# Two-layer trunk: relative attention with S5, then forget-gated attention

A Trainium2 kernel in Tile, and a series of changes to it. Each change is traced through the code, then its result is given.

Weights stream through `next_w`, which loads raw tiles on the sync queue and splits each into a high part (Scalar) and a remainder (Vector); `project` sums three matmuls per block into PSUM tiles of `ps_acc`. Layer 0 computes an S5 state-space branch, with its tables and chunk states in the pools `s5` and `s5b`, beside a 16-head attention masked in blocks of 64, then gates both and adds the output projection to `x`. Layer 1 runs 16 causal heads whose bias comes from cumulative log forget gates, and the final norm scales the sum before the stores to `out`. Tile generates the semaphores from the accesses of each tile. A slot shared under one tag passes to the next tile after the last reader of the previous one.

## The inputs

The reference program's inputs, by name, type and shape:

~~~text
x: float32 [1, 256, 2048]
norm_even_g: float32 [1, 2048]
w_in_even: float32 [1, 2048, 6144]
rel_bias: float32 [1, 16, 257]
s5_lambda_re: float32 [1, 64, 64]
s5_lambda_im: float32 [1, 64, 64]
s5_log_dt: float32 [1, 64]
s5_b_re: float32 [1, 64, 64, 16]
s5_b_im: float32 [1, 64, 64, 16]
s5_c_re: float32 [1, 64, 16, 64]
s5_c_im: float32 [1, 64, 16, 64]
s5_d: float32 [1, 64, 16]
w_glu: float32 [1, 1024, 1024]
b_glu: float32 [1, 1024]
w_out_even: float32 [1, 2048, 2048]
norm_odd_g: float32 [1, 2048]
w_in_odd: float32 [1, 2048, 8208]
b_forget: float32 [1, 16]
w_out_odd: float32 [1, 2048, 2048]
final_norm_g: float32 [2048]
~~~

## The kernel

This version passes the check below.

~~~python
import math
from contextlib import ExitStack
import concourse.bass as bass
import concourse.tile as tile
from concourse import mybir
from concourse._compat import with_exitstack
from concourse.masks import make_identity
F32 = mybir.dt.float32
F32R = mybir.dt.float32r
AF = mybir.ActivationFunctionType
ALU = mybir.AluOpType
AX = mybir.AxisListType
PSUM = bass.MemoryType.PSUM
DRAM = bass.MemoryType.DRAM
P = 128
L = 256
D = 2048
NT = 512
CK = 2
EPS = 1e-6
NEG = -1.0e30
LOWEST = -3.0e38
AH, AD = 16, 64
CH, CD = 16, 128
G, GC, PS5 = 64, 16, 64
TC, NCH = 8, 32
NGQ = 16
TWO_PI_1 = 6.28125
TWO_PI_2 = 0.0019340515136719
TWO_PI_3 = 2.0 * math.pi - TWO_PI_1 - TWO_PI_2
LN2_1 = 0.693359375
LN2_2 = math.log(2.0) - LN2_1
MAGIC = 12582912.0
PI_F = 3.1415925
@with_exitstack
def trunk(ctx: ExitStack, tc: tile.TileContext, a, out: bass.AP):
    nc = tc.nc
    const = ctx.enter_context(tc.tile_pool(name="const", bufs=1))
    wp = ctx.enter_context(tc.tile_pool(name="wp", bufs=3))
    actp = ctx.enter_context(tc.tile_pool(name="actp", bufs=1))
    dram = ctx.enter_context(tc.tile_pool(name="dram", bufs=1, space=DRAM))
    ps_acc = ctx.enter_context(tc.tile_pool(name="ps_acc", bufs=3, space=PSUM))
    ps_tr = ctx.enter_context(tc.tile_pool(name="ps_tr", bufs=3, space=PSUM))
    ps_sc = ctx.enter_context(tc.tile_pool(name="ps_sc", bufs=2, space=PSUM))
    warm = const.tile([P, 1], F32, name="warm")
    nc.vector.memset(warm, 0.0)
    nc.scalar.activation(warm, warm, AF.Exp)
    gE = const.tile([P, 16], F32, name="gE")
    nc.sync.dma_start(gE, a["gE"])
    xin = a["x"].rearrange("(t p) d -> p t d", p=P)
    ident = const.tile([P, P], F32, name="ident")
    make_identity(nc, ident)
    gO = const.tile([P, 16], F32, name="gO")
    nc.gpsimd.dma_start(gO, a["gO"])
    mhalf = const.tile([P, 2], F32, name="mhalf")
    nc.gpsimd.memset(mhalf, -0.5)
    def rstd_of(parts, name, n=2):
        ms, r, c = (const.tile([P, n], F32, name=f"{w}_{name}") for w in ("ms", "rs", "rc"))
        nc.vector.tensor_reduce(ms, parts, axis=AX.X, op=ALU.add)
        nc.vector.tensor_scalar(ms, ms, 1.0 / D, EPS, op0=ALU.mult, op1=ALU.add)
        nc.gpsimd.tensor_tensor(r, ms, mhalf[:, 0:n], op=ALU.pow)
        nc.vector.tensor_tensor(c, r, r, op=ALU.mult)
        nc.vector.tensor_tensor(c, c, ms, op=ALU.mult)
        nc.vector.tensor_scalar(c, c, -0.5, 1.5, op0=ALU.mult, op1=ALU.add)
        nc.vector.tensor_tensor(r, r, c, op=ALU.mult)
        return r
    def vexp(pool, dst, src, n, key):
        V = nc.vector
        xc, kf, r, p_ = (pool.tile([P, n], F32, name=f"ve{i}_{key}", tag=f"ve{i}", bufs=1) for i in range(4))
        ki = pool.tile([P, n], mybir.dt.int32, name=f"vei_{key}", tag="vei", bufs=1)
        V.tensor_scalar(xc, src, 89.0, -90.0, op0=ALU.min, op1=ALU.max)
        V.tensor_scalar(kf, xc, 1.0 / math.log(2.0), MAGIC, op0=ALU.mult, op1=ALU.add)
        V.tensor_scalar(kf, kf, MAGIC, -127.0, op0=ALU.subtract, op1=ALU.max)
        V.scalar_tensor_tensor(r, kf, -LN2_1, xc, op0=ALU.mult, op1=ALU.add)
        V.scalar_tensor_tensor(r, kf, -LN2_2, r, op0=ALU.mult, op1=ALU.add)
        V.tensor_scalar(kf, kf, 127.0, None, op0=ALU.add)
        V.tensor_copy(ki, kf)
        V.tensor_scalar(ki, ki, 23, None, op0=ALU.logical_shift_left)
        V.tensor_scalar(p_, r, 1.0 / 5040.0, None, op0=ALU.mult)
        for c in (1.0 / 720.0, 1.0 / 120.0, 1.0 / 24.0, 1.0 / 6.0, 0.5, 1.0):
            V.scalar_tensor_tensor(p_, p_, c, r, op0=ALU.add, op1=ALU.mult)
        V.scalar_tensor_tensor(dst, p_, 1.0, ki.bitcast(F32), op0=ALU.add, op1=ALU.mult)
    def split_T(src, c, g, dh, dl, name):
        for half in range(2):
            pt = ps_tr.tile([P, 2, L], F32, name=f"pt_{name}_{c}_{half}", tag="tr")
            for kk in range(2):
                kb = c * 4 + half * 2 + kk
                for t in range(2):
                    nc.tensor.transpose(pt[:, kk, t * P:(t + 1) * P],
                                        src[:, t, kb * P:(kb + 1) * P], ident)
            for kk in range(2):
                kb = c * 4 + half * 2 + kk
                nc.scalar.activation(dh[:, kb, :], pt[:, kk, :], AF.Copy, scale=g[:, kb:kb + 1])
                nc.vector.scalar_tensor_tensor(dl[:, kb, :], pt[:, kk, :], g[:, kb:kb + 1],
                                               dh[:, kb, :].bitcast(F32), op0=ALU.mult, op1=ALU.subtract)
    wpos = [0]
    def next_w(split=None, dst=None):
        i = wpos[0]
        wpos[0] += 1
        raw = wp.tile([P, CK * NT], F32, name=f"wr_{i}", tag="wr", bufs=4)
        if dst:
            wh, wl = dst
        else:
            wh = wp.tile([P, CK * NT], F32R, name=f"wh_{i}", tag="wh", bufs=3)
            wl = wp.tile([P, CK * NT], F32R, name=f"wl_{i}", tag="wl", bufs=3)
        step = NT if split else CK * NT
        for o in range(0, CK * NT, step):
            c = slice(o, o + step)
            nc.sync.dma_start(raw[:, c], a["w"][i][:, c])
            if split:
                split(o // NT)
            nc.scalar.activation(wh[:, c], raw[:, c], AF.Copy)
            nc.vector.tensor_tensor(wl[:, c], raw[:, c], wh[:, c].bitcast(F32), op=ALU.subtract)
        return wh, wl
    def project(ah, al, nkb, name, ready=None, by_token=False):
        acc = [ps_acc.tile([P, NT], F32, name=f"acc_{name}_{t}", tag="acc") for t in range(2)]
        def block(kb, wh, wl, t):
            c = slice(kb % CK * NT, (kb % CK + 1) * NT)
            sh, sl = ah[:, kb, t * P:(t + 1) * P], al[:, kb, t * P:(t + 1) * P]
            nc.tensor.matmul(acc[t], sh, wh[:, c], start=kb == 0, stop=False)
            nc.tensor.matmul(acc[t], sh, wl[:, c], start=False, stop=False)
            nc.tensor.matmul(acc[t], sl, wh[:, c], start=False, stop=kb == nkb - 1)
        if by_token:
            for t in range(2):
                for kb in range(nkb):
                    block(kb, *ready[kb // CK], t)
        else:
            for kc in range(nkb // CK):
                wh, wl = ready[kc] if ready else next_w()
                for kb in range(kc * CK, (kc + 1) * CK):
                    for t in range(2):
                        block(kb, wh, wl, t)
        return acc
    xTh = actp.tile([P, 16, L], F32R, name="xTh", tag="ah")
    xTl = actp.tile([P, 16, L], F32R, name="xTl", tag="al")
    l0 = ctx.enter_context(ExitStack())
    l0p = l0.enter_context(tc.tile_pool(name="l0p", bufs=1))
    s5bx, s5ax = ExitStack(), ExitStack()
    s5b = s5bx.enter_context(tc.tile_pool(name="s5b", bufs=1, side="right", reuse_waits="tile"))
    s5 = s5ax.enter_context(tc.tile_pool(name="s5", bufs=1, side="right", reuse_waits="tile"))
    xt = s5b.tile([P, 2, D], F32, name="xt", tag="X")
    xr = [s5b.tile([P, 8, L], F32, name=f"xTr_{c}", tag=t_) for c, t_ in enumerate(("un", "uT"))]
    pre = []
    def x_block(kb):
        src = xr[kb // 8][:, kb % 8, :]
        nc.scalar.activation(xTh[:, kb, :], src, AF.Copy, scale=gE[:, kb:kb + 1])
        nc.vector.scalar_tensor_tensor(xTl[:, kb, :], src, gE[:, kb:kb + 1],
                                       xTh[:, kb, :].bitcast(F32), op0=ALU.mult, op1=ALU.subtract)
    for k0, k1 in ((0, 2), (2, 4), (4, 8), (8, 12), (12, 16)):
        nc.sync.dma_start(xr[k0 // 8][:, k0 % 8:k0 % 8 + k1 - k0, :], a["xT"][:, k0:k1, :])
        if k0 == 0:
            pre.append(next_w(split=x_block))
            continue
        for kb in range(k0, k1):
            x_block(kb)
        pre.append(next_w())
        if k0 != 2:
            pre.append(next_w())
    r0 = r0q = None
    def rms0(xt):
        parts = const.tile([P, 2, 1], F32, name="ssp0")
        for t in range(2):
            nc.scalar.activation(xt[:, t, :], xt[:, t, :], AF.Square, accum_out=parts[:, t, :])
        r = rstd_of(parts, "0")
        rq = const.tile([P, 2], F32, name="r0q")
        nc.vector.tensor_scalar(rq, r, 1.0 / math.sqrt(AD), None, op0=ALU.mult)
        return r, rq
    u_d = dram.tile([L, G * GC], F32, name="u_d")
    y_d = dram.tile([L, G * GC], F32, name="y_d")
    k_d = dram.tile([NGQ, P, 2 * TC * GC], F32, name="k_d")
    m_d = dram.tile([8, P, 8, TC * GC], F32, name="m_d")
    uts = []
    for n in range(2):
        if n == 1:
            pre = [next_w() for _ in range(3)]
            for t in range(2):
                tc.keep_in_program_order(nc.sync.dma_start(xt[:, t, :], xin[:, t, :]))
                pre += [next_w() for _ in range(2)]
            r0, r0q = rms0(xt)
            pre.append(next_w())
            for t in range(2):
                nc.vector.tensor_scalar(uts[t], uts[t], r0[:, t:t + 1], None, op0=ALU.mult)
                nc.sync.dma_start(u_d[t * P:(t + 1) * P, 0:NT], uts[t])
        acc = project(xTh, xTl, 16, f"u{n}", pre)
        for t in range(2):
            ut = s5b.tile([P, NT], F32, name=f"ut_{n}_{t}", tag="ut", bufs=2)
            uts.append(ut)
            if n == 0:
                nc.scalar.copy(ut, acc[t])
            else:
                nc.scalar.activation(ut, acc[t], AF.Copy, scale=r0[:, t:t + 1])
                nc.sync.dma_start(u_d[t * P:(t + 1) * P, NT:], ut)
        if n == 0:
            def sm(name):
                return s5.tile([P, G], F32, name=name, tag="sm_" + name)
            lr, li, dt = sm("lr"), sm("li"), sm("dt")
            for h in range(2):
                nc.gpsimd.dma_start(lr[h * 64:(h + 1) * 64, :], a["s5lr"])
                nc.gpsimd.dma_start(li[h * 64:(h + 1) * 64, :], a["s5li"])
            nc.gpsimd.dma_start(dt, a["s5dt"].to_broadcast([P, G]))
            dcol = s5.tile([P, NGQ], F32, name="dcol")
            nc.gpsimd.dma_start(dcol, a["s5d"])
            sgn = s5.tile([P, 1], F32, name="sgn")
            nc.vector.memset(sgn[0:64, :], -1.0)
            nc.vector.memset(sgn[64:128, :], 1.0)
            nsgn = s5.tile([P, 1], F32, name="nsgn")
            nc.vector.memset(nsgn[0:64, :], 1.0)
            nc.vector.memset(nsgn[64:128, :], -1.0)
            ddiag = s5.tile([P, NGQ, GC], F32, name="ddiag")
            dmask = s5.tile([P, GC], F32, name="dmask")
            for g4 in range(4):
                nc.vector.tensor_copy(dmask[32 * g4:32 * g4 + 32, :],
                                      ident[32 * g4:32 * g4 + 32, 32 * g4:32 * g4 + GC])
            nc.vector.tensor_tensor(ddiag, dmask.unsqueeze(1).to_broadcast([P, NGQ, GC]),
                                    dcol.unsqueeze(2).to_broadcast([P, NGQ, GC]), op=ALU.mult)
            V = nc.vector
            mag, ang, kk_, ra, sn, cn, t0, t1 = (sm(n_) for n_ in ("mag", "ang", "kk", "ra", "sn", "cn", "t0", "t1"))
            vexp(s5, dt, dt, G, "dt")
            V.tensor_tensor(t0, lr, dt, op=ALU.mult)
            vexp(s5, mag, t0, G, "mag")
            V.tensor_tensor(ang, li, dt, op=ALU.mult)
            V.tensor_scalar(kk_, ang, 1.0 / (2.0 * math.pi), MAGIC, op0=ALU.mult, op1=ALU.add)
            V.tensor_scalar(kk_, kk_, MAGIC, None, op0=ALU.subtract)
            V.scalar_tensor_tensor(ra, kk_, -TWO_PI_1, ang, op0=ALU.mult, op1=ALU.add)
            V.scalar_tensor_tensor(ra, kk_, -TWO_PI_2, ra, op0=ALU.mult, op1=ALU.add)
            V.scalar_tensor_tensor(ra, kk_, -TWO_PI_3, ra, op0=ALU.mult, op1=ALU.add)
            V.tensor_scalar(ra, ra, PI_F, -PI_F, op0=ALU.min, op1=ALU.max)
            nc.scalar.activation(sn, ra, AF.Sin)
            V.tensor_scalar(t1, ra, -1.0, None, op0=ALU.mult)
            V.tensor_tensor(t1, t1, ra, op=ALU.max)
            V.tensor_scalar(t1, t1, -1.0, math.pi / 2, op0=ALU.mult, op1=ALU.add)
            nc.scalar.activation(cn, t1, AF.Sin)
            pr = s5.tile([P, 9, G], F32, name="pr")
            pi = s5.tile([P, 9, G], F32, name="pi")
            V.memset(pr[:, 0, :], 1.0)
            V.memset(pi[:, 0, :], 0.0)
            V.tensor_tensor(pr[:, 1, :], mag, cn, op=ALU.mult)
            V.tensor_tensor(pi[:, 1, :], mag, sn, op=ALU.mult)
            tp = s5.tile([P, 4, G], F32, name="tp")
            for lo_, cnt, mul in ((1, 1, 1), (1, 2, 2), (1, 4, 4)):
                dst = slice(mul + 1, mul + 1 + cnt)
                src = slice(lo_, lo_ + cnt)
                mr = pr[:, mul:mul + 1, :].to_broadcast([P, cnt, G])
                mi = pi[:, mul:mul + 1, :].to_broadcast([P, cnt, G])
                V.tensor_tensor(pr[:, dst, :], pr[:, src, :], mr, op=ALU.mult)
                V.tensor_tensor(tp[:, 0:cnt, :], pi[:, src, :], mi, op=ALU.mult)
                V.tensor_tensor(pr[:, dst, :], pr[:, dst, :], tp[:, 0:cnt, :], op=ALU.subtract)
                V.tensor_tensor(pi[:, dst, :], pi[:, src, :], mr, op=ALU.mult)
                V.tensor_tensor(tp[:, 0:cnt, :], pr[:, src, :], mi, op=ALU.mult)
                V.tensor_tensor(pi[:, dst, :], pi[:, dst, :], tp[:, 0:cnt, :], op=ALU.add)
            psg = s5.tile([P, 9, G], F32, name="psg")
            V.tensor_scalar(psg, pi, sgn, None, op0=ALU.mult)
            den, nr, cr, ci, cs, ncs = (s5.tile([P, G], F32, name=n_, tag="sm_" + t_) for n_, t_ in (
                ("den", "mag"), ("nr", "ang"), ("cr", "cr"), ("ci", "ra"), ("cs", "sn"), ("ncs", "cn")))
            V.tensor_tensor(den, lr, lr, op=ALU.mult)
            V.tensor_tensor(t0, li, li, op=ALU.mult)
            V.tensor_tensor(den, den, t0, op=ALU.add)
            V.reciprocal(den, den)
            V.tensor_scalar(nr, pr[:, 1, :], -1.0, None, op0=ALU.add)
            V.tensor_tensor(cr, nr, lr, op=ALU.mult)
            V.tensor_tensor(t0, pi[:, 1, :], li, op=ALU.mult)
            V.tensor_tensor(cr, cr, t0, op=ALU.add)
            V.tensor_tensor(cr, cr, den, op=ALU.mult)
            V.tensor_tensor(ci, pi[:, 1, :], lr, op=ALU.mult)
            V.tensor_tensor(t0, nr, li, op=ALU.mult)
            V.tensor_tensor(ci, ci, t0, op=ALU.subtract)
            V.tensor_tensor(ci, ci, den, op=ALU.mult)
            V.tensor_scalar(cs, ci, sgn, None, op0=ALU.mult)
            V.tensor_scalar(ncs, ci, nsgn, None, op0=ALU.mult)
            e2 = s5b.tile([P, 2, G], F32, name="e2")
            V.tensor_copy(e2[:, 0, :], psg[:, 8, :])
            V.tensor_scalar(e2[:, 1, :], psg[:, 8, :], -1.0, None, op0=ALU.mult)
            e1t = s5b.tile([P, G], F32, name="e1t")
            V.tensor_copy(e1t, pr[:, 8, :])
            m_in = []
            def tables(e):
                s0 = e * 8
                W = nc.gpsimd
                bc = s5.tile([P, 8, 4, GC], F32, name=f"bc_{e}", tag="bc", bufs=2)
                nc.sync.dma_start(bc, a["s5bc"][:, s0:s0 + 8])
                def gb(t_):
                    return t_[:, s0:s0 + 8].unsqueeze(2).to_broadcast([P, 8, GC])
                bb = s5.tile([P, 8, 32], F32, name=f"bb_{e}", tag="bb", bufs=2)
                W.memset(bb, 0.0)
                bw = s5.tile([P, 8, GC], F32, name=f"bw_{e}", tag="bw", bufs=2)
                tt = s5.tile([P, 8, GC], F32, name=f"tt_{e}", tag="tt", bufs=1)
                cc = s5.tile([P, 2, 8, GC], F32, name=f"cc_{e}", tag="cc", bufs=2)
                V.tensor_tensor(bb[:, :, 0:GC], bc[:, :, 0, :], gb(cr), op=ALU.mult)
                V.tensor_tensor(tt, bc[:, :, 1, :], gb(cs), op=ALU.mult)
                V.tensor_tensor(bb[:, :, 0:GC], bb[:, :, 0:GC], tt, op=ALU.add)
                V.tensor_tensor(bw, bc[:, :, 1, :], gb(cr), op=ALU.mult)
                V.tensor_tensor(tt, bc[:, :, 0, :], gb(ncs), op=ALU.mult)
                V.tensor_tensor(bw, bw, tt, op=ALU.add)
                W.tensor_scalar(cc[:, 0], bc[:, :, 2, :], nsgn, None, op0=ALU.mult)
                W.tensor_scalar(cc[:, 1], bc[:, :, 3, :], -1.0, None, op0=ALU.mult)
                def pw(t_, sl):
                    n_ = len(range(9)[sl])
                    return (t_[:, sl, s0:s0 + 8].rearrange("p l s -> p s l").unsqueeze(3)
                            .to_broadcast([P, 8, n_, GC]))
                w1 = s5.tile([P, 8, TC, GC], F32, name=f"w1_{e}", tag="w1", bufs=2)
                tw = s5.tile([P, 8, 9, GC], F32, name=f"tw_{e}", tag="tw", bufs=1)
                rev = slice(7, None, -1)
                bbb = bb[:, :, 0:GC].unsqueeze(2).to_broadcast([P, 8, TC, GC])
                bwb = bw.unsqueeze(2).to_broadcast([P, 8, TC, GC])
                V.tensor_tensor(w1, pw(pr, rev), bbb, op=ALU.mult)
                V.tensor_tensor(tw[:, :, 0:8, :], pw(psg, rev), bwb, op=ALU.mult)
                V.tensor_tensor(w1, w1, tw[:, :, 0:8, :], op=ALU.add)
                mx = s5.tile([P, 8, 9, GC], F32, name=f"mx_{e}", tag="mx", bufs=2)
                tm = s5.tile([P, 8, 9, GC], F32, name=f"tm_{e}", tag="tm", bufs=1)
                fwd = slice(0, 9)
                W.tensor_tensor(mx, pw(pr, fwd), cc[:, 0].unsqueeze(2).to_broadcast([P, 8, 9, GC]), op=ALU.mult)
                W.tensor_tensor(tm, pw(pi, fwd), cc[:, 1].unsqueeze(2).to_broadcast([P, 8, 9, GC]), op=ALU.mult)
                W.tensor_tensor(mx, mx, tm, op=ALU.add)
                nc.sync.dma_start(m_d[e], mx[:, :, 1:9, :].rearrange("p s l c -> p s (l c)"))
                mi_ = s5b.tile([P, 8, P], F32, name=f"min_{e}", tag="min", bufs=4)
                for q in range(2):
                    pm = ps_tr.tile([P, 4, P], F32, name=f"pm_{e}_{q}", tag="tr")
                    for k in range(4):
                        nc.tensor.transpose(pm[:, k, :], w1[:, q * 4 + k].rearrange("p l c -> p (l c)"), ident)
                    nc.scalar.copy(mi_[:, q * 4:q * 4 + 4, :], pm)
                m_in.append(mi_)
                pk = ps_sc.tile([P, 2, P], F32, name=f"pk_{e}", tag="sc")
                for k in range(2):
                    for g4 in range(4):
                        s_ = k * 4 + g4
                        nc.tensor.matmul(pk[32 * g4:32 * g4 + 32, k, :], bb[:, s_, :],
                                         mx[:, s_, 0:8, :].rearrange("p l c -> p (l c)"),
                                         start=True, stop=True, tile_position=(0, 32 * g4))
                ks = s5.tile([P, 2, 2 * P], F32, name=f"ks_{e}", tag="ks", bufs=1)
                nc.gpsimd.memset(ks[:, :, 0:P], 0.0)
                nc.scalar.copy(ks[:, :, P + GC:], pk[:, :, GC:])
                V.tensor_tensor(ks[:, :, P:P + GC], pk[:, :, 0:GC], ddiag[:, e * 2:e * 2 + 2, :], op=ALU.add)
                nc.sync.dma_start(k_d[e * 2:e * 2 + 2].rearrange("q p w -> p q w"), ks)
            NE_EARLY = 3
            for e in range(NE_EARLY):
                tables(e)
    un = s5b.tile([P, TC, G * GC // 4], F32, name="un", tag="un")
    for g4 in range(4):
        nc.sync.dma_start(un[32 * g4:32 * g4 + 32],
                            u_d[:, g4 * 256:(g4 + 1) * 256].rearrange("(n j) f -> n j f", j=TC))
    uT = s5b.tile([P, NGQ, P], F32, name="uT")
    for b in range(4):
        un4 = s5b.tile([P, 4, TC, GC], F32, name=f"un4_{b}", tag="un4", bufs=1)
        nc.scalar.copy(un4, un[:, :, b * 64:(b + 1) * 64].rearrange("p j (k c) -> p k j c", c=GC))
        pu = ps_tr.tile([P, 4, P], F32, name=f"pu_{b}", tag="tr")
        for k in range(4):
            nc.tensor.transpose(pu[:, k, :], un4[:, k].rearrange("p j c -> p (j c)"), ident)
        nc.scalar.copy(uT[:, b * 4:b * 4 + 4, :], pu)
    X = s5b.tile([P, 2, G, NCH + 1], F32, name="X")
    nc.gpsimd.memset(X[:, :, :, 0:1], 0.0)
    for e in range(8):
        if e >= NE_EARLY:
            tables(e)
        pv = ps_sc.tile([P, 2, P], F32, name=f"pv_{e}", tag="sc")
        for k in range(2):
            for g4 in range(4):
                nc.tensor.matmul(pv[32 * g4:32 * g4 + 32, k, :], uT[:, e * 2 + k, 32 * g4:32 * g4 + 32],
                                 m_in[e][:, k * 4 + g4, :], start=True, stop=True, tile_position=(0, 32 * g4))
        vs = s5b.tile([P, 2, 2, P], F32, name=f"vs_{e}", tag="vs", bufs=2)
        nc.scalar.copy(vs[:, 0], pv)
        nc.vector.tensor_copy(vs[:, 1, :, 0:64], pv[:, :, 64:128])
        nc.vector.tensor_copy(vs[:, 1, :, 64:128], pv[:, :, 0:64])
        pt = ps_tr.tile([P, 2, 2, P], F32, name=f"pvt_{e}", tag="tr")
        for w in range(2):
            for k in range(2):
                nc.tensor.transpose(pt[:, w, k, :], vs[:, w, k, :], ident)
        for w in range(2):
            nc.scalar.copy(X[:, w, e * 8:e * 8 + 8, 1:],
                           pt[:, w].rearrange("p k (g n) -> p (k g) n", n=NCH))
    s5ax.close()
    e1 = e1t.unsqueeze(1).to_broadcast([P, 2, G])
    st1 = s5b.tile([P, 2, G], F32, name="st1")
    st2 = s5b.tile([P, 2, G], F32, name="st2")
    for n in range(1, NCH - 1):
        cur = X[:, :, :, n]
        V.tensor_tensor(st2, e2, X[:, ::-1, :, n], op=ALU.mult)
        V.tensor_tensor(st1, e1, cur, op=ALU.mult)
        V.tensor_tensor(st2, st2, X[:, :, :, n + 1], op=ALU.add)
        V.tensor_tensor(X[:, :, :, n + 1], st1, st2, op=ALU.add)
    zb = l0p.tile([P, 2, 2 * NT], F32, name="zb")
    zaT = l0p.tile([P, 8, L], F32, name="zaT")
    def gate(z_, nm, n):
        acc = project(xTh, xTl, 16, f"{nm}{n}")
        for t in range(2):
            nc.scalar.activation(z_[:, t, n * NT:(n + 1) * NT], acc[t], AF.Silu, scale=r0[:, t:t + 1])
    gate(zb, "zb", 0)
    for n in range(2):
        acc = project(xTh, xTl, 16, f"za{n}")
        for t in range(2):
            zt = s5b.tile([P, NT], F32, name=f"za_{n}_{t}", tag="ut", bufs=2)
            nc.scalar.activation(zt, acc[t], AF.Silu, scale=r0[:, t:t + 1])
            pz = ps_tr.tile([P, 4, P], F32, name=f"pz_{n}_{t}", tag="tr")
            for k in range(4):
                nc.tensor.transpose(pz[:, k, :], zt[:, k * P:(k + 1) * P], ident)
            nc.scalar.copy(zaT[:, n * 4:n * 4 + 4, t * P:(t + 1) * P], pz)
    at = l0.enter_context(tc.tile_pool(name="at", bufs=2, reuse_waits="tile"))
    yTh = at.tile([P, 8, L], F32R, name="yTh", bufs=1)
    yTl = at.tile([P, 8, L], F32R, name="yTl", bufs=1)
    def scores(qT, kT, rows, keys):
        pscs = [ps_sc.tile([P, 3, P], F32, name=f"psc_{key}", tag="sc") for key in keys]
        for psc, r in zip(pscs, rows):
            nc.tensor.matmul(psc[:, 0, :], qT[r, 0:P], kT[r, 0:P], start=True, stop=True)
        for psc, r in zip(pscs, rows):
            nc.tensor.matmul(psc[:, 1:3, :], qT[r, P:L], kT[r, 0:L], start=True, stop=True)
        return pscs
    def probs(pool, psc, bias0, bias1, key, scaled=False):
        lg = pool.tile([P, 3, P], F32, name=f"lg_{key}", tag="lg")
        mx_ = pool.tile([P, 2], F32, name=f"mx_{key}", tag="mxs", bufs=3)
        nc.vector.tensor_tensor_reduce(lg[:, 0, :], psc[:, 0, :], bias0, 1.0, LOWEST,
                                       ALU.add, ALU.max, mx_[:, 0:1])
        nc.vector.tensor_tensor_reduce(lg[:, 1:3, :], psc[:, 1:3, :], bias1, 1.0, LOWEST,
                                       ALU.add, ALU.max, mx_[:, 1:2])
        nm = pool.tile([P, 2], F32, name=f"nm_{key}", tag="nms", bufs=3)
        nc.vector.tensor_scalar(nm, mx_, -1.0, None, op0=ALU.mult)
        sm_ = pool.tile([P, 2], F32, name=f"sm_{key}", tag="sms", bufs=3)
        nc.scalar.activation(lg[:, 0, :], lg[:, 0, :], AF.Exp, bias=nm[:, 0:1], accum_out=sm_[:, 0:1])
        nc.scalar.activation(lg[:, 1:3, :], lg[:, 1:3, :], AF.Exp, bias=nm[:, 1:2], accum_out=sm_[:, 1:2])
        rs = pool.tile([P, 2], F32, name=f"rs_{key}", tag="rss", bufs=10)
        nc.vector.reciprocal(rs, sm_)
        if scaled:
            nc.vector.tensor_scalar(lg[:, 0, :], lg[:, 0, :], rs[:, 0:1], None, op0=ALU.mult)
            nc.vector.tensor_scalar(lg[:, 1:3, :], lg[:, 1:3, :], rs[:, 1:2], None, op0=ALU.mult)
        pp = ps_tr.tile([P, 3, P], F32, name=f"pp_{key}", tag="tr")
        for b in range(3):
            nc.tensor.transpose(pp[:, b, :], lg[:, b, :], ident)
        pT = pool.tile([P, 3, P], F32, name=f"pT_{key}", tag="pT", bufs=5)
        nc.vector.tensor_copy(pT, pp)
        return pT, rs
    def out_T(o_, w, dh, dl, kb, key):
        po = ps_tr.tile([P, L], F32, name=f"po_{key}", tag="tr")
        for t in range(2):
            nc.tensor.transpose(po[:, t * P:(t + 1) * P], o_[:, t, :], ident)
        nc.scalar.copy(dh[:, kb, :], po)
        nc.vector.tensor_tensor(dl[:, kb, :], po, dh[:, kb, :].bitcast(F32), op=ALU.subtract)
    def s5_final():
        yn = s5b.tile([P, TC, 256], F32, name="yn", tag="un")
        for e in range(8):
            tt_ = s5b.tile([P, 8, P], F32, name=f"T_{e}", tag="min", bufs=4)
            for j in range(TC):
                (nc.gpsimd if j % 8 >= 5 else nc.sync).dma_start(
                    tt_[j * GC:(j + 1) * GC],
                    k_d[e * 2:e * 2 + 2, :, P - GC * j:2 * P - GC * j]
                    .rearrange("k (g c) w -> c (k g) w", c=32)[0:GC])
            mo = s5b.tile([P, 8, P], F32, name=f"mo_{e}", tag="min", bufs=4)
            nc.sync.dma_start(mo, m_d[e])
            py = ps_sc.tile([P, 2, TC, GC], F32, name=f"py_{e}", tag="sc")
            for k in range(2):
                gq = e * 2 + k
                for g4 in range(4):
                    sl = slice(32 * g4, 32 * g4 + 32)
                    nc.tensor.matmul(py[sl, k], uT[:, gq, sl], tt_[:, k * 4 + g4, :],
                                     start=True, stop=False, tile_position=(0, 32 * g4))
                for g4 in range(4):
                    sl = slice(32 * g4, 32 * g4 + 32)
                    nc.tensor.matmul(py[sl, k], X[:, 0, gq * 4 + g4, 0:NCH], mo[:, k * 4 + g4, :],
                                     start=False, stop=True, tile_position=(0, 32 * g4))
            nc.scalar.activation(
                yn[:, :, e * 32:(e + 1) * 32].rearrange("p i (k c) -> p k i c", c=GC), py, AF.Gelu_apprx_tanh)
        for g4 in range(4):
            nc.sync.dma_start(y_d[:, g4 * 256:(g4 + 1) * 256].rearrange("(n j) f -> n j f", j=TC),
                                yn[32 * g4:32 * g4 + 32])
        for hh in range(2):
            for ih in range(2):
                py = ps_tr.tile([P, 4, P], F32, name=f"pyt_{hh}_{ih}", tag="tr")
                for k in range(4):
                    nc.tensor.transpose(py[:, k, :], yn[:, ih * 4 + k, hh * P:(hh + 1) * P], ident)
                src = py.rearrange("p i (g n) -> p g n i", n=NCH)
                def dst(t_):
                    return (t_.rearrange("p (g h) (n i) -> p h g n i", h=2, i=TC)
                            [:, hh, :, :, ih * 4:ih * 4 + 4])
                nc.scalar.copy(dst(yTh), src)
                nc.vector.tensor_tensor(dst(yTl), src, dst(yTh).bitcast(F32), op=ALU.subtract)
    rbx = a["rbx"]
    for hf in range(2):
        q = at.tile([P, 2, NT], F32, name=f"q_{hf}", tag="qk")
        acc = project(xTh, xTl, 16, f"q{hf}")
        for t in range(2):
            nc.scalar.activation(q[:, t, :], acc[t], AF.Copy, scale=r0q[:, t:t + 1])
        k = at.tile([P, 2, NT], F32, name=f"k_{hf}", tag="qk")
        acc = project(xTh, xTl, 16, f"k{hf}")
        for t in range(2):
            nc.scalar.activation(k[:, t, :], acc[t], AF.Copy, scale=r0[:, t:t + 1])
        work = []
        for hp in range(4):
            pqk = ps_tr.tile([P, 2, L], F32, name=f"pqk_{hf}_{hp}", tag="tr")
            for w, src in ((0, q), (1, k)):
                for t in range(2):
                    nc.tensor.transpose(pqk[:, w, t * P:(t + 1) * P], src[:, t, hp * P:(hp + 1) * P], ident)
            qkT = at.tile([P, 2, L], F32, name=f"qkT_{hf}_{hp}", tag="qkT")
            nc.scalar.copy(qkT, pqk)
            bt = at.tile([P, 2, L], F32, name=f"bt_{hf}_{hp}", tag="bt")
            h0 = hf * 8 + hp * 2
            nc.sync.dma_start(bt, bass.AP(rbx.tensor, rbx.offset + h0 * 384, [[1, P], [384, 2], [1, L]]))
            nc.gpsimd.memset(bt[0:64, :, 0:64], NEG)
            pscs = scores(qkT[:, 0, :], qkT[:, 1, :], [slice(0, 64), slice(64, 128)], [f"a{h0}", f"a{h0 + 1}"])
            for hh in range(2):
                work.append(probs(at, pscs[hh], bt[:, hh, P - 1::-1], bt[:, hh, ::-1], f"a{h0 + hh}", scaled=True))
        if hf == 0:
            s5_final()
            s5bx.close()
            res = ctx.enter_context(tc.tile_pool(name="res", bufs=1, side="right", reuse_waits="tile"))
            x = res.tile([P, 2, D], F32, name="xr")
            catx = l0.enter_context(tc.tile_pool(name="catx", bufs=1, side="right", reuse_waits="tile"))
            cTh = catx.tile([P, 16, L], F32R, name="cTh")
            cTl = catx.tile([P, 16, L], F32R, name="cTl")
        v = at.tile([P, 2, NT], F32, name=f"v_{hf}", tag="v", bufs=1)
        acc = project(xTh, xTl, 16, f"v{hf}")
        for t in range(2):
            nc.scalar.activation(v[:, t, :], acc[t], AF.Copy, scale=r0[:, t:t + 1])
        for hp in range(4):
            kb = hf * 4 + hp
            po = ps_sc.tile([P, L], F32, name=f"poa_{hf}_{hp}", tag="sc")
            for b in range(2):
                for hh in range(2):
                    pT = work[hp * 2 + hh][0]
                    c = slice(hh * 64, hh * 64 + 64)
                    vc = slice(hp * P + hh * 64, hp * P + hh * 64 + 64)
                    if b == 0:
                        nc.tensor.matmul(po[c, :], v[:, 0, vc], pT[:, 0:2, :], start=True, stop=False,
                                         tile_position=(0, hh * 64))
                    else:
                        nc.tensor.matmul(po[c, P:L], v[:, 1, vc], pT[:, 2, :], start=False, stop=True,
                                         tile_position=(0, hh * 64))
            og = at.tile([P, L], F32, name=f"og_{hf}_{hp}", tag="og", bufs=4)
            nc.vector.tensor_tensor(og, po, zaT[:, kb, :], op=ALU.mult)
            nc.scalar.copy(cTh[:, kb, :], og)
            nc.vector.tensor_tensor(cTl[:, kb, :], og, cTh[:, kb, :].bitcast(F32), op=ALU.subtract)
    gate(zb, "zb", 1)
    for n in range(2):
        c = slice(n * NT, (n + 1) * NT)
        y = catx.tile([P, 2, NT], F32, name=f"y_{n}")
        nc.sync.dma_start(y, y_d[:, c].rearrange("(t p) f -> p t f", p=P))
        nc.gpsimd.tensor_tensor(zb[:, :, c], zb[:, :, c], y, op=ALU.mult)
    for n in range(2):
        bg = at.tile([P, NT], F32, name=f"bg_{n}", tag="bt")
        nc.sync.dma_start(bg, a["bglu"][:, n * NT:(n + 1) * NT].to_broadcast([P, NT]))
        acc = project(yTh, yTl, 8, f"glu{n}")
        ob = at.tile([P, 2, NT], F32, name=f"ob_{n}", tag="qk")
        for t in range(2):
            nc.vector.tensor_tensor(ob[:, t, :], acc[t], bg, op=ALU.add)
            nc.scalar.activation(ob[:, t, :], ob[:, t, :], AF.Sigmoid)
            nc.vector.tensor_tensor(ob[:, t, :], ob[:, t, :], zb[:, t, n * NT:(n + 1) * NT], op=ALU.mult)
        for k in range(4):
            out_T(ob[:, :, k * P:(k + 1) * P], P, cTh, cTl, 8 + n * 4 + k, f"b{n}_{k}")
    x1Th = actp.tile([P, 16, L], F32R, name="x1Th", tag="ah")
    x1Tl = actp.tile([P, 16, L], F32R, name="x1Tl", tag="al")
    ssp1 = const.tile([P, 2, 4], F32, name="ssp1")
    for n in range(4):
        acc = project(cTh, cTl, 16, f"oe{n}")
        tc.keep_in_program_order(nc.sync.dma_start(x[:, :, n * NT:(n + 1) * NT], xin[:, :, n * NT:(n + 1) * NT]))
        for t in range(2):
            xs = x[:, t, n * NT:(n + 1) * NT]
            nc.vector.tensor_tensor(xs, acc[t], xs, op=ALU.add)
            sq = wp.tile([P, NT], F32, name=f"sq1_{n}_{t}", tag="sq", bufs=2)
            nc.scalar.activation(sq, xs, AF.Square, accum_out=ssp1[:, t, n:n + 1])
        split_T(x, n, gO, x1Th, x1Tl, "x1")
    l0.close()
    l1 = ctx.enter_context(tc.tile_pool(name="l1", bufs=2))
    r1 = rstd_of(ssp1, "1")
    r1q = const.tile([P, 2], F32, name="r1q")
    nc.vector.tensor_scalar(r1q, r1, 1.0 / math.sqrt(CD), None, op0=ALU.mult)
    oTh = l1.tile([P, 16, L], F32R, name="oTh", bufs=1)
    oTl = l1.tile([P, 16, L], F32R, name="oTl", bufs=1)
    def forget():
        tri = const.tile([P, 3 * P], F32, name="tri")
        nc.gpsimd.memset(tri[:, 0:P], 0.0)
        nc.gpsimd.memset(tri[:, P:3 * P], 1.0)
        nc.gpsimd.affine_select(tri[:, P:2 * P], tri[:, P:2 * P], pattern=[[1, P]], compare_op=ALU.is_ge,
                                fill=0.0, base=0, channel_multiplier=-1)
        wfr = l1.tile([P, 16 * CH], F32, name="wfr", bufs=1)
        nc.sync.dma_start(wfr, a["wf"])
        wfh = l1.tile([P, 16, CH], F32R, name="wfh", bufs=1)
        wfl = l1.tile([P, 16, CH], F32R, name="wfl", bufs=1)
        wf3 = wfr.rearrange("p (k h) -> p k h", h=CH)
        nc.scalar.copy(wfh, wf3)
        nc.vector.tensor_tensor(wfl, wf3, wfh.bitcast(F32), op=ALU.subtract)
        bf = l1.tile([P, CH], F32, name="bf", bufs=1)
        nc.sync.dma_start(bf, a["bf"].to_broadcast([P, CH]))
        pf = ps_sc.tile([P, L], F32, name="pf", tag="sc")
        for kb in range(16):
            nc.tensor.matmul(pf[0:CH, :], wfh[:, kb, :], x1Th[:, kb, :], start=kb == 0, stop=False)
            nc.tensor.matmul(pf[0:CH, :], wfl[:, kb, :], x1Th[:, kb, :], start=False, stop=False)
            nc.tensor.matmul(pf[0:CH, :], wfh[:, kb, :], x1Tl[:, kb, :], start=False, stop=kb == 15)
        fsb = l1.tile([CH, L], F32, name="fsb", bufs=1)
        nc.scalar.copy(fsb, pf[0:CH, :])
        pft = ps_tr.tile([P, 2, CH], F32, name="pft", tag="tr")
        for t in range(2):
            nc.tensor.transpose(pft[:, t, :], fsb[:, t * P:(t + 1) * P], ident[0:CH, 0:CH])
        fx = l1.tile([P, 2, CH], F32, name="fx", bufs=1)
        for t in range(2):
            nc.vector.scalar_tensor_tensor(fx[:, t, :], pft[:, t, :], r1[:, t:t + 1], bf, op0=ALU.mult, op1=ALU.add)
        lf = l1.tile([P, 2, CH], F32, name="lf", bufs=1)
        nc.scalar.activation(lf, fx, AF.Abs)
        lf2, fx2 = lf.rearrange("p t h -> p (t h)"), fx.rearrange("p t h -> p (t h)")
        fe = l1.tile([P, 2 * CH], F32, name="fe", bufs=1)
        fl = l1.tile([P, 2 * CH], F32, name="fl", bufs=1)
        nc.vector.tensor_scalar(fe, lf2, -1.0, None, op0=ALU.mult)
        vexp(l1, fe, fe, 2 * CH, "fe")
        nc.vector.tensor_scalar(fe, fe, 1.0, None, op0=ALU.add)
        nc.scalar.activation(fl, fe, AF.Ln)
        nc.vector.tensor_scalar(lf2, fl, -1.0, None, op0=ALU.mult)
        vexp(l1, lf2, lf2, 2 * CH, "fl")
        nc.vector.tensor_tensor(fe, fe, lf2, op=ALU.mult)
        nc.vector.scalar_tensor_tensor(fl, fe, -1.0, fl, op0=ALU.add, op1=ALU.add)
        nc.vector.scalar_tensor_tensor(lf2, fx2, 0.0, fl, op0=ALU.min, op1=ALU.subtract)
        pc = ps_sc.tile([P, 2, CH], F32, name="pc", tag="sc")
        U = tri[:, P:2 * P]
        nc.tensor.matmul(pc[:, 0, :], U, lf[:, 0, :], start=True, stop=True)
        nc.tensor.matmul(pc[:, 1, :], tri[:, 2 * P:3 * P], lf[:, 0, :], start=True, stop=False)
        nc.tensor.matmul(pc[:, 1, :], U, lf[:, 1, :], start=False, stop=True)
        cum = l1.tile([P, 2, CH], F32, name="cum", bufs=1)
        nc.vector.tensor_copy(cum, pc)
        pct = ps_sc.tile([P, L], F32, name="pct", tag="sc")
        nc.tensor.matmul(pct[0:CH, :], lf[:, 0, :], tri[:, P:3 * P], start=True, stop=False)
        nc.tensor.matmul(pct[0:CH, :], lf[:, 1, :], tri[:, 0:2 * P], start=False, stop=True)
        nck = l1.tile([CH, L], F32, name="nck", bufs=1)
        nc.scalar.activation(nck, pct[0:CH, :], AF.Copy, scale=-1.0)
        nck_d = dram.tile([CH, L], F32, name="nck_d")
        nc.sync.dma_start(nck_d, nck)
        return cum, nck_d
    for g in range(4):
        q = l1.tile([P, 2, NT], F32, name=f"cq_{g}", tag="cqk")
        acc = project(x1Th, x1Tl, 16, f"cq{g}")
        for t in range(2):
            nc.scalar.activation(q[:, t, :], acc[t], AF.Copy, scale=r1q[:, t:t + 1])
        if g == 0:
            cum, nck_d = forget()
        k = l1.tile([P, 2, NT], F32, name=f"ck_{g}", tag="cqk")
        acc = project(x1Th, x1Tl, 16, f"ck{g}")
        for t in range(2):
            nc.scalar.activation(k[:, t, :], acc[t], AF.Copy, scale=r1[:, t:t + 1])
        ckb = l1.tile([P, 4, L], F32, name=f"ckb_{g}", tag="ckb")
        nc.sync.dma_start(ckb, nck_d[g * 4:g * 4 + 4, :].rearrange("h l -> (h l)").unsqueeze(0)
                          .to_broadcast([P, 4 * L]))
        work = []
        for hh in range(4):
            h = g * 4 + hh
            pqk = ps_tr.tile([P, 2, L], F32, name=f"pcqk_{h}", tag="tr")
            for w, src in ((0, q), (1, k)):
                for t in range(2):
                    nc.tensor.transpose(pqk[:, w, t * P:(t + 1) * P], src[:, t, hh * P:(hh + 1) * P], ident)
            qkT = l1.tile([P, 2, L], F32, name=f"cqkT_{h}", tag="cqkT")
            nc.scalar.copy(qkT, pqk)
            bt = l1.tile([P, 3, P], F32, name=f"cbt_{h}", tag="cbt")
            W = nc.gpsimd
            W.tensor_scalar(bt[:, 0, :], ckb[:, hh, 0:P], cum[:, 0, h:h + 1], None, op0=ALU.add)
            W.tensor_scalar(bt[:, 1:3, :], ckb[:, hh, :], cum[:, 1, h:h + 1], None, op0=ALU.add)
            for b in (0, 2):
                W.affine_select(bt[:, b, :], bt[:, b, :], pattern=[[-1, P]], compare_op=ALU.is_ge,
                                fill=NEG, base=0, channel_multiplier=1)
            psc, = scores(qkT[:, 0, :], qkT[:, 1, :], [slice(0, P)], [f"c{h}"])
            work.append(probs(l1, psc, bt[:, 0, :], bt[:, 1:3, :], f"c{h}"))
        v = l1.tile([P, 2, NT], F32, name=f"cv_{g}", tag="cv", bufs=1)
        acc = project(x1Th, x1Tl, 16, f"cv{g}")
        for t in range(2):
            nc.scalar.activation(v[:, t, :], acc[t], AF.Copy, scale=r1[:, t:t + 1])
        z = l1.tile([P, 2, NT], F32, name=f"cz_{g}", tag="cz", bufs=1)
        acc = project(x1Th, x1Tl, 16, f"cz{g}")
        for t in range(2):
            nc.scalar.activation(z[:, t, :], acc[t], AF.Silu, scale=r1[:, t:t + 1])
        for hh in range(4):
            h = g * 4 + hh
            pT, rs = work[hh]
            po = ps_sc.tile([P, 2, P], F32, name=f"poc_{h}", tag="sc")
            og = l1.tile([P, 2, P], F32, name=f"cog_{h}", tag="cog")
            vc = slice(hh * P, (hh + 1) * P)
            nc.tensor.matmul(po[:, 0, :], pT[:, 0, :], v[:, 0, vc], start=True, stop=True)
            nc.tensor.matmul(po[:, 1, :], pT[:, 1, :], v[:, 0, vc], start=True, stop=False)
            nc.tensor.matmul(po[:, 1, :], pT[:, 2, :], v[:, 1, vc], start=False, stop=True)
            for t in range(2):
                nc.vector.scalar_tensor_tensor(og[:, t, :], po[:, t, :], rs[:, t:t + 1], z[:, t, vc],
                                               op0=ALU.mult, op1=ALU.mult)
            out_T(og, P, oTh, oTl, h, f"c{h}")
    gF = l1.tile([P, D], F32, name="gF", bufs=1)
    nc.sync.dma_start(gF, a["gF"].to_broadcast([P, D]))
    ssp2 = const.tile([P, 2, 4], F32, name="ssp2")
    ov = out.rearrange("(t p) d -> p t d", p=P)
    def add_tile(n, acc, t):
        xs = x[:, t, n * NT:(n + 1) * NT]
        nc.vector.tensor_tensor(xs, acc[t], xs, op=ALU.add)
        sq = wp.tile([P, NT], F32, name=f"sq2_{n}_{t}", tag="sq", bufs=2)
        nc.scalar.activation(sq, xs, AF.Square, accum_out=ssp2[:, t, n:n + 1])
        return xs
    for n in range(3):
        acc = project(oTh, oTl, 16, f"oo{n}")
        for t in range(2):
            xs = add_tile(n, acc, t)
            nc.gpsimd.tensor_tensor(xs, xs, gF[:, n * NT:(n + 1) * NT], op=ALU.mult)
    lh = actp.tile([P, 4, CK * NT], F32R, name="lh", tag="ah")
    ll = actp.tile([P, 4, CK * NT], F32R, name="ll", tag="al")
    lx = [l1.tile([P, CK * NT], F32R, name=f"lx{i}", tag="cqk") for i in range(2)]
    held = [next_w(dst=None if i < 3 else (lh[:, i - 3, :], ll[:, i - 3, :]) if i < 7 else lx) for i in range(8)]
    acc = project(oTh, oTl, 16, "oo3", held, by_token=True)
    for t in range(2):
        xs = add_tile(3, acc, t)
        r2 = rstd_of(ssp2[:, t:t + 1, :], f"2{t}", 1)
        nc.vector.scalar_tensor_tensor(xs, xs, r2, gF[:, 3 * NT:], op0=ALU.mult, op1=ALU.mult)
        nc.sync.dma_start(ov[:, t, 3 * NT:], xs)
        for c in range(3):
            xs = x[:, t, c * NT:(c + 1) * NT]
            if c == 0:
                nc.scalar.activation(xs, xs, AF.Copy, scale=r2)
            else:
                nc.vector.tensor_scalar(xs, xs, r2, None, op0=ALU.mult)
            nc.sync.dma_start(ov[:, t, c * NT:(c + 1) * NT], xs)
def _lay(inputs):
    import numpy as np
    f = {k: np.asarray(v) for k, v in inputs.items()}
    def tiles(w, n0, n1):
        w = w[:, n0 * NT:n1 * NT]
        K, N = w.shape
        w = w.reshape(K // (CK * P), CK, P, N // NT, NT).transpose(3, 0, 2, 1, 4)
        return w.reshape(-1, P, CK * NT)
    we, wo = f["w_in_even"][0], f["w_in_odd"][0]
    q, k, v, u, za, zb = 0, 2, 4, 6, 8, 10
    order = [u, u + 1, zb, za, za + 1, q, k, v, q + 1, k + 1, v + 1, zb + 1]
    parts = [tiles(we, n, n + 1) for n in order]
    parts.append(tiles(f["w_glu"][0], 0, 2))
    parts.append(tiles(f["w_out_even"][0], 0, 4))
    for g in range(4):
        parts += [tiles(wo, n, n + 1) for n in (g, 4 + g, 8 + g, 12 + g)]
    parts.append(tiles(f["w_out_odd"][0], 0, 4))
    perm = np.array([(s % 4) * NGQ + s // 4 for s in range(G)])
    def lanes(re, im):
        return np.concatenate([re, im], 0)
    bre, bim = (f[n][0].transpose(1, 0, 2)[:, perm] for n in ("s5_b_re", "s5_b_im"))
    cre, cim = (f[n][0].transpose(2, 0, 1)[:, perm] for n in ("s5_c_re", "s5_c_im"))
    bc = np.stack([lanes(bre, bim), lanes(bim, bre), lanes(cre, cim), lanes(cim, cre)], 2)
    d = f["s5_d"][0].reshape(4, NGQ, GC).transpose(0, 2, 1)
    dpad = np.zeros((4, 32, NGQ), d.dtype)
    dpad[:, :GC] = d
    rb = f["rel_bias"][0]
    ext = np.concatenate([rb[:, 1:], np.repeat(rb[:, 256:], 128, 1)], 1)
    return {
        "x": f["x"][0],
        "xT": f["x"][0].T.reshape(16, P, L).transpose(1, 0, 2),
        "w": np.concatenate(parts, 0),
        "wf": wo[:, 4 * D:].reshape(16, P, CH).transpose(1, 0, 2).reshape(P, 16 * CH),
        "gE": f["norm_even_g"][0].reshape(16, P).T,
        "gO": f["norm_odd_g"][0].reshape(16, P).T,
        "gF": f["final_norm_g"].reshape(1, D),
        "rbx": ext,
        "bglu": f["b_glu"],
        "bf": f["b_forget"],
        "s5lr": f["s5_lambda_re"][0][perm].T,
        "s5li": f["s5_lambda_im"][0][perm].T,
        "s5dt": f["s5_log_dt"][0][perm].reshape(1, G),
        "s5d": dpad.reshape(P, NGQ),
        "s5bc": bc,
    }
def _build(arrays):
    import concourse.bacc as bacc
    nc = bacc.Bacc("TRN2", target_bir_lowering=False, num_devices=1)
    aps = {n: nc.dram_tensor(f"in_{n}_dram", v.shape, mybir.dt.from_np(v.dtype), kind="ExternalInput").ap()
           for n, v in arrays.items()}
    out = nc.dram_tensor("out_0_dram", (L, D), F32, kind="ExternalOutput").ap()
    with tile.TileContext(nc, schedule_with_timeline_sim=True) as tc:
        trunk(tc, aps, out)
    return nc
def kernel(**inputs):
    import numpy as np
    from concourse.bass_utils import run_bass_kernel_spmd
    arrays = {n: np.ascontiguousarray(v) for n, v in _lay(inputs).items()}
    nc = _build(arrays)
    r = run_bass_kernel_spmd(nc, [{f"in_{n}_dram": v for n, v in arrays.items()}], core_ids=[0])
    return r.results[0]["out_0_dram"].reshape(1, L, D)
~~~

## The check

Each version is built for the chip and then run in the instruction-level simulator with its race detector on. The run must end, and the outputs must be finite and agree with the reference within bounds. A version can fail by a data race (a PSUM bank conflict among them), a semaphore race, a deadlock, NaN or inf, wrong values, a read of memory that it has not written, or a refusal by the build. The simulator fills memory that was never written with NaN and refuses most reads of bytes that still belong to an earlier tile. Tile gives a tile its slot at its first write; tiles of one tag take their slots in the order in which the code first writes them, while other ready work may be reordered; a deadlock over slots is found when the kernel is built.

## Change 1, to the kernel above

~~~diff
--- before.py
+++ after.py
@@ -183,7 +183,7 @@
                 nc.sync.dma_start(u_d[t * P:(t + 1) * P, 0:NT], uts[t])
         acc = project(xTh, xTl, 16, f"u{n}", pre)
         for t in range(2):
-            ut = s5b.tile([P, NT], F32, name=f"ut_{n}_{t}", tag="ut", bufs=2)
+            ut = s5b.tile([P, NT], F32, name=f"ut_{n}_{t}", tag="ut", bufs=3)
             uts.append(ut)
             if n == 0:
                 nc.scalar.copy(ut, acc[t])
@@ -387,7 +387,7 @@
     for n in range(2):
         acc = project(xTh, xTl, 16, f"za{n}")
         for t in range(2):
-            zt = s5b.tile([P, NT], F32, name=f"za_{n}_{t}", tag="ut", bufs=2)
+            zt = s5b.tile([P, NT], F32, name=f"za_{n}_{t}", tag="ut", bufs=3)
             nc.scalar.activation(zt, acc[t], AF.Silu, scale=r0[:, t:t + 1])
             pz = ps_tr.tile([P, 4, P], F32, name=f"pz_{n}_{t}", tag="tr")
             for k in range(4):
@@ -562,7 +562,7 @@
     oTh = l1.tile([P, 16, L], F32R, name="oTh", bufs=1)
     oTl = l1.tile([P, 16, L], F32R, name="oTl", bufs=1)
     def forget():
-        tri = const.tile([P, 3 * P], F32, name="tri")
+        tri = l1.tile([P, 3 * P], F32, name="tri", bufs=1)
         nc.gpsimd.memset(tri[:, 0:P], 0.0)
         nc.gpsimd.memset(tri[:, P:3 * P], 1.0)
         nc.gpsimd.affine_select(tri[:, P:2 * P], tri[:, P:2 * P], pattern=[[1, P]], compare_op=ALU.is_ge,
~~~

The change raises `bufs` of the tag `ut` from 2 to 3 at both of its requests and moves the tile `tri` from the pool `const` to the pool `l1` with `bufs=1`. Two things are to be checked: whether every pool open alongside `s5b` still fits in SBUF with a third `ut` slot, and whether `tri` in `l1` keeps its bytes until the last matmul of `forget` has read it.

Per partition, padded to 32 bytes, `const` without `tri` holds 1,248 bytes, `wp` 45,056, `actp` 32,768 and `l0p` 16,384, together 95,456. A `ut` slot is 512 × 4 = 2,048 bytes, so `s5b` grows from 61,696 to 63,744. Beside `s5` with 51,904 the sum is 211,104. After `s5ax.close()`, beside `at` with 52,320, it is 211,520. The SBUF page of the Trainium skill leaves about 208 KiB, so both stages fit. Both requests under the tag say `bufs=3`.

`forget` is called once, under `if g == 0:`, so `tri` is the only tile of its tag and one slot serves it. The first memset into it waits for the readers of the closed `l0p` and `at`, whose bytes `l1` takes over; none of those readers needs `tri`. Two memsets and an `affine_select` on GpSimd write it, and five matmuls into `pc` and `pct` read it, which Tile orders by these accesses. `l1` stays open to the end of `trunk`, so no later tile takes the bytes.

Verdict: it passes the check.

Result: the version passed the check.

## Change 2, on top of change 1

~~~diff
--- before.py
+++ after.py
@@ -277,7 +277,9 @@
                 s0 = e * 8
                 W = nc.gpsimd
                 bc = s5.tile([P, 8, 4, GC], F32, name=f"bc_{e}", tag="bc", bufs=2)
-                nc.sync.dma_start(bc, a["s5bc"][:, s0:s0 + 8])
+                bd = nc.sync.dma_start(bc, a["s5bc"][:, s0:s0 + 8])
+                if e == 0:
+                    tc.keep_in_program_order(bd)
                 def gb(t_):
                     return t_[:, s0:s0 + 8].unsqueeze(2).to_broadcast([P, 8, GC])
                 bb = s5.tile([P, 8, 32], F32, name=f"bb_{e}", tag="bb", bufs=2)
~~~

The change names the load of `bc_0` in `tables` `bd` and, for `e == 0` only, passes it to `tc.keep_in_program_order`. Two things are to be checked: whether everything that the load of `bc_0` waits for can finish without an instruction held behind that load, and whether the later kept loads into `xt` and `x` can still be issued in the order in which the code writes them.

`bc_0` is the first tile of the tag `bc`, which has 2 slots, in `s5`, whose bytes no earlier tile held. Its source `a["s5bc"]` is a kernel input. Before it on the sync queue stand the loads of `gE`, of `xr` and of weights 0 to 7. With 4 `wr` slots and 3 `wh` slots, raw load 7 waits for the casts of weight 3, and these wait for the `u0` matmuls on weight 0. Those matmuls read `xTh`, `xTl` and weight tiles only, so everything in front of the load finishes without it.

The kept loads follow in code as `bc_0`, `xt` for t = 0 and 1, then `x` for n = 0 to 3. Between `bc_0` and `xt` the sync queue carries the loads of `bc_1` and `bc_2`, the stores to `m_d` and `k_d` for e = 0 to 2, and weights 8 to 10; none of them waits for `xt`. `xt` is the first tile of the tag `X`. `x` waits for readers in `s5b`, ending in `s5_final()`, which needs no byte of `x`. The order closes no circle.

Verdict: it passes the check.

Result: the version passed the check.

## Change 3, to the kernel above

~~~diff
--- before.py
+++ after.py
@@ -417,9 +417,6 @@
         nc.scalar.activation(lg[:, 1:3, :], lg[:, 1:3, :], AF.Exp, bias=nm[:, 1:2], accum_out=sm_[:, 1:2])
         rs = pool.tile([P, 2], F32, name=f"rs_{key}", tag="rss", bufs=10)
         nc.vector.reciprocal(rs, sm_)
-        if scaled:
-            nc.vector.tensor_scalar(lg[:, 0, :], lg[:, 0, :], rs[:, 0:1], None, op0=ALU.mult)
-            nc.vector.tensor_scalar(lg[:, 1:3, :], lg[:, 1:3, :], rs[:, 1:2], None, op0=ALU.mult)
         pp = ps_tr.tile([P, 3, P], F32, name=f"pp_{key}", tag="tr")
         for b in range(3):
             nc.tensor.transpose(pp[:, b, :], lg[:, b, :], ident)
@@ -435,9 +432,9 @@
     def s5_final():
         yn = s5b.tile([P, TC, 256], F32, name="yn", tag="un")
         for e in range(8):
-            tt_ = s5b.tile([P, 8, P], F32, name=f"T_{e}", tag="min", bufs=4)
+            tt_ = s5b.tile([P, 8, P], F32, name=f"T_{e}", tag="min", bufs=3)
             for j in range(TC):
-                (nc.gpsimd if j % 8 >= 5 else nc.sync).dma_start(
+                nc.sync.dma_start(
                     tt_[j * GC:(j + 1) * GC],
                     k_d[e * 2:e * 2 + 2, :, P - GC * j:2 * P - GC * j]
                     .rearrange("k (g c) w -> c (k g) w", c=32)[0:GC])
~~~

The change deletes the `scaled` multiplications by `rs` from `probs`, lowers `bufs` of the `T_` tiles from 4 to 3, and issues all their loads from `nc.sync`. Two things are to be checked: whether every head's output in `cTh` and `cTl` is divided by its softmax sums, and whether the requests for `min_`, `T_` and `mo_` give the tag `min` one consistent slot count.

In layer 0 `probs` is called with `scaled=True`, and the attention then takes `pT = work[hp * 2 + hh][0]`, leaving `rs` unused. The line for `og` multiplies `po` by `zaT` alone, and blocks 0 to 7 of `cTh` and `cTl` come from `og`. With the two multiplications deleted nothing divides these 16 heads: every query's output is multiplied by its sum of exponentials. Layer 1 applies `rs` itself in `og`. This is a fault of values, which the build does not check.

In `s5b` the tag `min` is first requested by `mi_` in `tables`, with `bufs=4`, for all eight values of e before `s5_final` is entered. There the first request is `T_0`, same pool and same tag, now with `bufs=3`; `mo_0` would follow with 4. One tag has one shared set of slots, so four and three cannot both be its size. The move of the loads to `nc.sync` plays no part. The build stops at the request for `T_0`, so no value that lacks the division is ever computed.

Verdict: the build refuses it.

Result: the version was refused by the build.

~~~text
AssertionError: In a pool, same tags must have the same bufs, align_bytes and offset, but bufs 3 != 4 or align_bytes 32 != 32 or offset None != None for min
  line 761, in kernel: nc = _build(arrays)
  line 755, in _build: trunk(tc, aps, out)
  line 496, in trunk: s5_final()
  line 435, in s5_final: tt_ = s5b.tile([P, 8, P], F32, name=f"T_{e}", tag="min", bufs=3)
~~~
